# A change to a kernel

A Trainium2 kernel in raw Bass. Each change is traced through the code before it is run; then its result is given, and at the end why.

## The inputs

From the reference program:

~~~python
D_MODEL = 1024
BATCH = 1
SEQ = 1024
DEPTH = 1
D_MIX = D_MODEL
D_CONV = D_MIX // 2
CONV_GROUPS = 8
CONV_WIDTH = 31
D_HGRN = D_MIX - D_CONV
HGRN_HEADS = 4
HGRN_HEAD_DIM = D_HGRN // HGRN_HEADS
HGRN_CHUNK = 64
D_IN = 2 * D_CONV + 4 * D_HGRN
PEER_HEADS = 8
PEER_KEY_DIM = 256
PEER_N_KEYS = 128
PEER_N_EXPERTS = PEER_N_KEYS * PEER_N_KEYS
PEER_TOPK = 16
PEER_BLOCK = 128
EPS = 1e-6
kernel_name = "hybrid_conv_hgrn2_peer_block"
_drawn_inputs = setup_inputs
def setup_inputs(seed: int = 0) -> dict:
    key = jax.random.key(seed)
    ks = jax.random.split(key, 16)
    f32 = jnp.float32
    nrm = lambda k, shp, sc: jax.random.normal(k, shp, f32) * sc
    return {
        "x": jax.random.normal(ks[0], (BATCH, SEQ, D_MODEL), f32),
        "norm_mix_g": 1.0 + nrm(ks[1], (DEPTH, D_MODEL), 0.02),
        "w_in": nrm(ks[2], (DEPTH, D_MODEL, D_IN), D_MODEL ** -0.5),
        "conv_w": nrm(ks[3], (DEPTH, CONV_WIDTH, D_CONV), CONV_WIDTH ** -0.5),
        "conv_b": nrm(ks[4], (DEPTH, D_CONV), 0.02),
        "conv_norm_g": 1.0 + nrm(ks[5], (DEPTH, D_CONV), 0.02),
        "conv_norm_b": nrm(ks[6], (DEPTH, D_CONV), 0.02),
        "hgrn_lb_logits": nrm(ks[7], (DEPTH + 1, D_HGRN), 0.1),
        "hgrn_norm_g": 1.0 + nrm(ks[8], (DEPTH, D_HGRN), 0.02),
        "w_out": nrm(ks[9], (DEPTH, D_MIX, D_MODEL), D_MIX ** -0.5),
        "norm_ffn_g": 1.0 + nrm(ks[10], (DEPTH, D_MODEL), 0.02),
        "peer_w_query": nrm(ks[11], (DEPTH, D_MODEL, PEER_HEADS * PEER_KEY_DIM), D_MODEL ** -0.5),
        "peer_sub_keys": nrm(ks[12], (DEPTH, PEER_HEADS, 2, PEER_N_KEYS, PEER_KEY_DIM // 2),
                             (PEER_KEY_DIM // 2) ** -0.5),
        "peer_u": nrm(ks[13], (DEPTH, PEER_N_EXPERTS, D_MODEL), D_MODEL ** -0.5),
        "peer_v": nrm(ks[14], (DEPTH, PEER_N_EXPERTS, D_MODEL), 0.5),
        "final_norm_g": 1.0 + nrm(ks[15], (D_MODEL,), 0.02),
    }
def setup_inputs(seed=0):
    import zlib
    import numpy as np
    out = dict(_drawn_inputs(seed))
    spreads = {}
    factors = {}
    for name, (base, spread) in spreads.items():
        noise = np.random.default_rng([zlib.crc32(name.encode()), seed]).standard_normal(out[name].shape)
        drawn = base * np.exp(spread * noise) if base else spread * noise
        out[name] = __import__('jax').numpy.asarray(drawn.astype(out[name].dtype))
    for name, factor in factors.items():
        out[name] = (out[name] * factor).astype(out[name].dtype)
    return out
~~~

## The kernel

This version passes the check below. Parts that the changes do not touch are left out, as marked.

~~~python
from contextlib import ExitStack
import concourse.bass as bass
from concourse import mybir
from concourse.bass import ds
P = 128
T = 1024
D = 1024
TB = T // P
KC = D // P
HALF = 512
NH = T // HALF
CG = 4
# ... lines 13 to 16 left out
LEVELS = 6
# ... lines 18 to 22 left out
GT = 32
# ... lines 24 to 29 stand in the diff
F32 = mybir.dt.float32
# ... lines 31 to 36 left out
for _name, _n in (("mix_g", KC), ("ffn_g", KC), ("conv_w", CG * TAPS), ("conv_b", CG), ("conv_g", CG),
                  ("conv_nb", CG), ("hgrn_g", CG), ("lb0", CG), ("lb1", CG)):
# ... lines 39 to 44 stand in the diff
    ms_done = sems(f"{label}_ms")
# ... lines 46 to 53 left out
    with block as blk:
        @blk.sync
        def _(sp):
            if load is not None:
                for t in range(TB):
                    sp.dma_start(src[:, t, :], load[t * P:(t + 1) * P, :]).then_inc(loaded[t], 16)
        @blk.scalar
        def _(act):
            for t in range(TB):
                if load is not None:
                    act.wait_ge(loaded[t], 16)
                act.activation(scaled[:, t, :], src[:, t, :], ACT.Square,
                               accum_out=ss[:, t:t + 1]).then_inc(sq_done, 1)
            act.wait_ge(ms_done, 1)
            act.activation(rms, ms, ACT.Sqrt).then_inc(rms_done, 1)
            for k in range(KC):
                act.wait_ge(tp_done, 2 * k + 1)
                act.activation(dst[:, k, 0:HALF], psum[:, (2 * k) % 4, :], ACT.Copy,
                               scale=gain[:, k:k + 1]).then_inc(out_a, 1)
        @blk.vector
        def _(dve):
            dve.wait_ge(sq_done, TB)
            dve.tensor_scalar(ms, ss, 1.0 / D, EPS, ALU.mult, ALU.add).then_inc(ms_done, 1)
            dve.wait_ge(rms_done, 1)
            dve.reciprocal(rstd, rms).then_inc(rstd_done, 1)
            dve.wait_ge(rstd_done, 1)
            for t in range(TB):
                dve.tensor_scalar(scaled[:, t, :], src[:, t, :], rstd[:, t:t + 1], None,
                                  ALU.mult).then_inc(scaled_done, 1)
            for k in range(KC):
                dve.wait_ge(tp_done, 2 * k + 2)
                dve.tensor_scalar(dst[:, k, HALF:T], psum[:, (2 * k + 1) % 4, :], gain[:, k:k + 1], None,
                                  ALU.mult).then_inc(out_v, 1)
        @blk.tensor
        def _(pe):
            for k in range(KC):
                for h, evacuated in ((0, out_a), (1, out_v)):
                    if k == 0:
                        pe.wait_ge(scaled_done, 4 * h + 4)
                    if k >= 2:
                        pe.wait_ge(evacuated, k - 1)
                    for j in range(4):
                        t = 4 * h + j
                        last = pe.transpose(psum[:, (2 * k + h) % 4, j * P:(j + 1) * P],
                                            scaled[:, t, k * P:(k + 1) * P], ident)
                    last.then_inc(tp_done, 1)
def hybrid_block(nc, x, const_f, const_b, const_m, params, w_stream, w_v, w_out, w_q, keys, u_t, v_t,
                 final_g, out, gates):
    top = ExitStack()
    with top:
        def sb(ctx, name, shape, dt):
            return ctx.enter_context(nc.sbuf_tensor(name, shape, dt))
        def sems(name):
            return top.enter_context(nc.semaphore(name))
# ... lines 108 to 111 left out
        cb = sb(top, "cb", [P, P + T], BF16)
        iota128, restart = cb[:, 0:P], cb[:, P:P + T]
# ... lines 114 to 116 left out
        region_y = sb(top, "region_y", [P, 8, T], F32)
        region_x = sb(top, "region_x", [P, 8, T], F32)
# ... lines 119 to 121 left out
        with nc.Block() as blk:
            @blk.sync
            def _(sp):
                sp.dma_start(cf[:, :], const_f).then_inc(const_in, 16)
                sp.dma_start(cb[:, :], const_b).then_inc(const_in, 16)
                sp.dma_start(par[:, :], params).then_inc(const_in, 16)
                sp.wait_ge(const_in, 48)
# ... lines 129 to 141 left out
        with ExitStack() as ctx:
            scores = sb(ctx, "scores", [P, TB, HP, NK], F32)
            with ExitStack() as inner:
                xn2 = sb(inner, "xn2", [P, KC, T], F32)
# ... lines 146 to 150 left out
            with ExitStack() as inner:
                sel_t = sb(inner, "sel_t", [P, 3, T], F32)
# ... lines 153 to 160 left out
def mixer(nc, ctx, sb, sems, psum, xn, y, ident, group_mean, head_mean, restart, const_m, param, lbs,
# ... lines 162 to 164 left out
    logf = sb(ctx, "logf", [P, CG, T], F32)
    key = sb(ctx, "key", [P, CG, T], F32)
    glu = sb(ctx, "glu", [P, CG, PAD + T], F32)
    qry = sb(ctx, "qry", [P, CG, T], F32)
    gte = sb(ctx, "gte", [P, CG, T], F32)
# ... lines 170 to 177 left out
    proj = [sems(f"proj{b}") for b in range(4)]
    proj_out = [sems(f"proj_out{b}") for b in range(4)]
    val_mm = sems("val_mm")
    val_ok = sems("val_ok")
    pad_ok = sems("pad_ok")
    lb_step = sems("lb_step")
    lb_exp = sems("lb_exp")
    f_ok = sems("f_ok")
    ln_ok = sems("ln_ok")
    glu_ok = sems("glu_ok")
    conv = sems("conv")
    F_PAIRS, GATE_PAIRS, A_PAIRS, Q_PAIRS, G_PAIRS = (0, 2), (2, 4), (4, 6), (6, 8), (8, 10)
# ... lines 190 to 200 stand in the diff
        @blk.tensor
        def _(pe):
            def pairs(first, end):
                with pe.Fori(first, end) as pair:
                    for s in range(W_SLOTS):
# ... lines 206 to 212 stand in the diff
                                                 start=(k == 0), stop=(k == KC - 1))
                            last.then_inc(proj[b], 1)
            pairs(F_PAIRS[0], A_PAIRS[1])
# ... lines 216 to 222 stand in the diff
                last.then_inc(val_mm, 1)
# ... lines 224 to 230 stand in the diff
                with act.Fori(*pairs) as pair:
# ... lines 232 to 238 stand in the diff
                return act.activation(key[:, ds(c, 1), h * HALF:(h + 1) * HALF], ps, ACT.Sigmoid, scale=-1.0)
# ... lines 240 to 242 left out
                return lambda ps, c, h: act.activation(buf[:, ds(c, 1), h * HALF:(h + 1) * HALF], ps, ACT.Silu)
# ... lines 244 to 262 stand in the diff
                pool.tensor_scalar(key[:, c, :], key[:, c, :], omlb[:, c:c + 1], 1.0,
                                   ALU.mult, ALU.mult).then_inc(f_ok, 1)
        @blk.vector
# ... lines 266 to 304 stand in the diff
    used = [0]
# ... lines 306 to 318 left out
    LV = LEVELS
    init = sems("hg_init")
    x_sub, x_exp, k_mul, q_mul = sems("x_sub"), sems("x_exp"), sems("k_mul"), sems("q_mul")
    sc_mm, sc_ok = sems("sc_mm"), sems("sc_ok")
    kt_mm, kt_ok = sems("kt_mm"), sems("kt_ok")
    u_mm, s_ok, o_mm, o_ok = sems("u_mm"), sems("s_ok"), sems("o_mm"), sems("o_ok")
    def bank(i):
        return psum[:, i, :].rearrange("p (h t) -> p h t", h=CG)
# ... lines 327 to 341 stand in the diff
                        bs = b_blk[:, hh, :].rearrange("p (s i) -> p s i", i=2 * hs)
                        ref = bs[:, :, hs - 1:hs].to_broadcast([P, P // (2 * hs), 2 * hs])
# ... lines 344 to 375 stand in the diff
                                                        op0=ALU.mult, op1=ALU.add)
                    last.then_inc(s_ok, 1)
        @blk.scalar
        def _(act):
            with act.Fori(0, TB) as n:
# ... lines 381 to 426 stand in the diff
                                             start=True, stop=True)
                        else:
# ... lines 429 to 455 stand in the diff
                                         stop=(c == 1), skip_group_check=True)
                    last.then_inc(o_mm, 1)
# ... lines 458 to 460 left out
    CV = 2 * CG
    mean_mm, mean_ok, sq_ok, ms_mm = sems("cn_mean_mm"), sems("cn_mean_ok"), sems("cn_sq"), sems("cn_ms_mm")
# ... lines 463 to 519 stand in the diff
    wo = sb(ctx, "wo", [P, KC, D], F32)
    wo_in, x_in, o_mm, h_ok = sems("wo_in"), sems("x_in"), sems("wo_mm"), sems("h_ok")
    with nc.Block() as blk:
        @blk.sync
        def _(sp):
            sp.dma_start(wo[:, :, :], w_out.rearrange("(k p) n -> p k n", p=P)).then_inc(wo_in, 16)
            sp.dma_start(h_acc[:, :, :], x.rearrange("(t p) n -> p t n", p=P)).then_inc(x_in, 16)
        @blk.tensor
        def _(pe):
            pe.wait_ge(wo_in, 16)
            for i in range(2 * TB):
                t, h = i // 2, i % 2
                if i >= 8:
                    pe.wait_ge(h_ok, i - 7)
                for k in range(KC):
                    last = pe.matmul(psum[:, i % 8, :], y[:, k, t * P:(t + 1) * P],
                                     wo[:, k, h * HALF:(h + 1) * HALF], start=(k == 0), stop=(k == KC - 1))
                last.then_inc(o_mm, 1)
        @blk.vector
        def _(dve):
            dve.wait_ge(x_in, 16)
            for i in range(2 * TB):
                t, h = i // 2, i % 2
                dve.wait_ge(o_mm, i + 1)
                a = h_acc[:, t, h * HALF:(h + 1) * HALF]
                dve.tensor_tensor(a, a, psum[:, i % 8, :], ALU.add).then_inc(h_ok, 1)
def queries(nc, ctx, sb, sems, psum, xn2, xh, xl, w_q, keys, scores):
    wr = sb(ctx, "wq_ring", [P, 2, D], F32)
    qt = sb(ctx, "qt", [P, 2, T], F32)
# ... lines 549 to 551 left out
    q_mm = [sems(f"q_mm{b}") for b in range(4)]
    q_ok = [sems(f"q_ok{b}") for b in range(4)]
    s_mm = [sems(f"s_mm{b}") for b in range(4)]
    s_ok = [sems(f"s_ok{b}") for b in range(4)]
    hi_ok = sems("xh_ok")
    lo_ok = sems("xl_ok")
# ... lines 558 to 567 stand in the diff
        def _(pe):
            pe.wait_ge(k_in, 16)
            with pe.Fori(0, HP // 2) as pair:
                for s in range(2):
# ... lines 572 to 578 stand in the diff
                                             start=(k == 0), stop=(k == KC - 1))
                        last.then_inc(q_mm[b], 1)
# ... lines 581 to 588 stand in the diff
                                             kt[:, ds(2 * pair + s, 1), :].rearrange("p a n -> p (a n)"),
                                             start=True, stop=True)
                        last.then_inc(s_mm[b], 1)
        @blk.scalar
# ... lines 593 to 600 stand in the diff
                act.activation(xh[:, k, :], xn2[:, k, :], ACT.Copy).then_inc(hi_ok, 1)
# ... lines 602 to 608 stand in the diff
            with dve.Fori(0, HP // 2) as pair:
# ... lines 610 to 616 stand in the diff
def top_experts(nc, ctx, sb, sems, psum, scores, ident, iota16, sel_t):
# ... lines 618 to 632 left out
    sc_in, step, e_ok = sems("tk_in"), sems("tk_step"), sems("tk_e_ok")
    picked, found = sems("tk_picked"), sems("tk_found")
    tp, tp_ok = sems("tk_tp"), sems("tk_tp_ok")
    spare = sb(ctx, "tk_spare", [P, 2], F32)
# ... lines 637 to 651 stand in the diff
        def _(dve):
            with dve.Fori(0, TB) as n:
                done = [0]
# ... lines 655 to 663 stand in the diff
                then(last)
# ... lines 665 to 700 left out
                last.then_inc(picked, 1)
# ... lines 702 to 721 stand in the diff
                        a = hit[:, i, h * TOPK:(h + 1) * TOPK, :]
                        last = pool.tensor_tensor(a, a, idx, ALU.mult)
                last.then_inc(found, 1)
# ... lines 725 to 732 stand in the diff
def dense_gates(nc, ctx, sb, sems, psum, sel_t, iota128, gates):
    RING = 2
    NB = 4
    hot = sb(ctx, "hot", [P, RING, 4, 3, P], BF16)
    glo = sb(ctx, "glo", [P, T], F32)
    ghi = sb(ctx, "ghi", [P, T], BF16)
    tile = sb(ctx, "g_tile", [P, 2, NK, GT], F32)
# ... lines 740 to 755 stand in the diff
                        i2 = sel_t[:, 1, ds(t, 1)]
# ... lines 757 to 760 left out
                                                 ALU.is_equal, ALU.mult)
                    last.then_inc(hot_ok, 1)
        @blk.tensor
# ... lines 764 to 771 stand in the diff
                            last = pe.matmul(psum[:, b, j * P:(j + 1) * P], hot[:, r, j, 0, :],
                                             hot[:, r, j, part, :], start=(part == 1), stop=(part == 2))
                    last.then_inc(g_mm, 1)
        @blk.scalar
# ... lines 776 to 797 stand in the diff
# ... lines 798 to 801 left out
    gt = sb(ctx, "gt", [P, 2, T // GT, CPG, GT], F32)
    ge = sb(ctx, "ge", [P, 4, HALF], F32)
    wh = sb(ctx, "wh", [P, 2, CPG, T], BF16)
    wl = sb(ctx, "wl", [P, 2, CPG, T], BF16)
# ... lines 806 to 815 left out
    def slots(eng, slot):
        slot(0, 0)
        with eng.Fori(0, GROUPS // 2 - 1) as i:
# ... lines 819 to 825 left out
    with nc.Block() as blk:
        @blk.sync
        def _(sp):
            def load_gates(g, par):
                sp.wait_ge(a_w, g * U)
                sp.dma_start(gt[:, par, :, :, :].rearrange("p b c t -> p b (c t)"),
                             gates.rearrange("b p (g n) -> g p b n", g=GROUPS)[ds(g, 1), :, :, :].rearrange(
                                 "g p b n -> (g p) b n")).then_inc(g_in[par], 16)
            def load(stage, table, arrived, split, g, c):
                sp.wait_ge(split, g * CPG + (c + 1))
                sp.dma_start(stage[:, c % 2, :], table[ds(g * CPG + c, 1), :, :].rearrange(
# ... lines 837 to 847 left out
            slots(sp, slot)
# ... lines 849 to 888 left out
        def _(act):
            def split(stage, high, arrived, done, g, c):
                act.wait_ge(arrived[c % 2], g * (8 * CPG) + (16 * (c // 2) + 16))
                act.activation(high, stage[:, c % 2, :], ACT.Copy).then_inc(done, 1)
# ... lines 893 to 911 left out
        def _(pool):
            def low(stage, high, lo, highs, done, g, c):
                pool.wait_ge(highs, g * CPG + (c + 1))
                pool.tensor_tensor(lo, stage[:, c % 2, :], high, ALU.subtract).then_inc(done, 1)
# ... lines 916 to 933 left out
        def _(dve):
            def weigh(g, par):
                dve.wait_ge(g_in[par], (g - par) * 8 + 16)
                for c in range(CPG):
                    for h in range(NH):
                        k = 2 * c + h
                        dve.wait_ge(a_ge, g * U + (k + 1 + FREE_GE))
                        nb = HALF // GT
                        a = ge[:, k % 4, :].rearrange("p (b t) -> p b t", t=GT)
# ... lines 943 to 958 left out
def final_norm(nc, ctx, sb, sems, h_acc, small, final_g, out):
    fg = sb(ctx, "fg", [P, D], F32)
    sq = sb(ctx, "fsq", [P, TB, D], F32)
    g_in, sq_ok, ms_ok, rms_ok, rs_ok = (sems(n) for n in ("fg_in", "f_sq", "f_ms", "f_rms", "f_rs"))
    o_ok = sems("f_out")
    stored = sems("stored")
    ss, ms, rms, rstd = (small[:, TB * i:TB * (i + 1)] for i in range(4))
    with nc.Block() as blk:
        @blk.sync
        def _(sp):
            sp.dma_start(fg[:, :], final_g).then_inc(g_in, 16)
            for t in range(TB):
                sp.wait_ge(o_ok, t + 1)
                sp.dma_start(out[t * P:(t + 1) * P, :], sq[:, t, :]).then_inc(stored, 16)
            sp.wait_ge(stored, 16 * TB)
        @blk.scalar
        def _(act):
            for t in range(TB):
                act.activation(sq[:, t, :], h_acc[:, t, :], ACT.Square, accum_out=ss[:, t:t + 1]).then_inc(sq_ok, 1)
            act.wait_ge(ms_ok, 1)
            act.activation(rms, ms, ACT.Sqrt).then_inc(rms_ok, 1)
        @blk.vector
        def _(dve):
            dve.wait_ge(sq_ok, TB)
            dve.tensor_scalar(ms, ss, 1.0 / D, EPS, ALU.mult, ALU.add).then_inc(ms_ok, 1)
            dve.wait_ge(rms_ok, 1)
            dve.reciprocal(rstd, rms).then_inc(rs_ok, 1)
            dve.wait_ge(rs_ok, 1)
            dve.wait_ge(g_in, 16)
            for t in range(TB):
                dve.scalar_tensor_tensor(out=sq[:, t, :], in0=h_acc[:, t, :], scalar=rstd[:, t:t + 1],
                                         in1=fg[:, :], op0=ALU.mult, op1=ALU.mult).then_inc(o_ok, 1)
def _layout(i):
# ... lines 992 to 999 left out
    restart = np.ones((P, T), f)
# ... lines 1001 to 1008 left out
    cols = lambda v, n: np.asarray(v, f).reshape(n, P).T
# ... lines 1010 to 1012 left out
    conv_w = np.asarray(i["conv_w"])[0].T.reshape(CG, P, TAPS).transpose(1, 0, 2).reshape(P, CG * TAPS)
# ... lines 1014 to 1017 left out
    return {
        "x": c(np.asarray(i["x"]).reshape(T, D)),
# ... lines 1020 to 1032 left out
def kernel(**inputs):
# ... lines 1034 to 1040 left out
    args.append(nc.dram_tensor("out_0_dram", (T, D), F32, kind="ExternalOutput").ap())
    args.append(nc.dram_tensor("gates_dram", (T // GT, P, NK * GT), F32, kind="Internal").ap())
    hybrid_block(nc, *args)
    r = run(nc, [arrays], core_ids=[0])
    return np.asarray(r.results[0]["out_0_dram"]).reshape(1, T, D)
~~~

## The check

Each version is built for the chip and then run in the instruction-level simulator with its race detector on. The run must end, and the outputs must be finite and agree with the reference within bounds. A version can fail by a data race, a semaphore race, a deadlock, NaN or inf, wrong values, a read of memory that it has not written, or a refusal by the build. The simulator fills memory that was never written with NaN and refuses most reads of bytes that still belong to an earlier tile. The race detector takes semaphore waits and drains, with what follows from them, as order. Queue order serves between TensorE's matmuls and transposes, except in the row-tile case below; on another engine it does not order a compute instruction's write after an earlier compute instruction's read, whatever the distance. It also counts as data races, when nothing orders them, two engines on one PSUM bank and 32-partition quadrant, reads included; two matmuls from different row tiles of one tiling mode into one bank and quadrant; and two Pool instructions in which different Q7 cores both read or both write the same 16 partitions, the cores being counted from each operand's start partition. A wait on an engine's compute instruction covers its earlier compute instructions. Most reads of SBUF or PSUM bytes last written under another tensor's name are refused, padding included.

## Change 1, to the kernel above

~~~diff
--- before.py
+++ after.py
@@ -24,6 +24,7 @@
 CPG = 4
 GROUPS = NK // CPG
 EPS = 1e-6
+BASE = 1
 NEG = -3.0e38
 ALU = mybir.AluOpType
 ACT = mybir.ActivationFunctionType
@@ -39,6 +40,9 @@
     PAR[_name] = (_at, _at + _n)
     _at += _n
 NPAR = _at
+def begin(sp, counters):
+    for c in counters:
+        sp.sem_inc(c, BASE)
 def norm_and_transpose(nc, sems, label, src, load, scaled, small, psum, ident, gain, dst, src_gate):
     loaded = [sems(f"{label}_x{t}") for t in range(TB)] if load is not None else None
     sq_done = sems(f"{label}_sq")
@@ -190,11 +194,12 @@
     with nc.Block() as blk:
         @blk.sync
         def _(sp):
+            begin(sp, [*proj, *proj_out, val_mm, val_ok, pad_ok, lb_step, lb_exp, f_ok, ln_ok, conv])
             sp.dma_start(wv, w_v).then_inc(wv_in, 16)
             sp.dma_start(cm[:, :], const_m).then_inc(masks_in, 16)
             with sp.Fori(0, G_PAIRS[1]) as pair:
                 for s in range(W_SLOTS):
-                    sp.wait_ge(proj[2 * s + 1], pair)
+                    sp.wait_ge(proj[2 * s + 1], BASE + pair)
                     sp.dma_start(wr[:, s, :], w_stream[ds(pair * W_SLOTS + s, 1), :, :].rearrange(
                         "a p n -> (a p) n")).then_inc(w_in[s], 16)
             sp.wait_ge(masks_in, 16)
@@ -206,7 +211,7 @@
                         pe.wait_ge(w_in[s], 16 * pair + 16)
                         for h in range(NH):
                             b = 2 * s + h
-                            pe.wait_ge(proj_out[b], pair)
+                            pe.wait_ge(proj_out[b], BASE + pair)
                             for k in range(KC):
                                 last = pe.matmul(psum[:, b, :], wr[:, s, k * P:(k + 1) * P],
                                                  xn[:, k, h * HALF:(h + 1) * HALF],
@@ -216,7 +221,7 @@
             pe.wait_ge(wv_in, 16)
             for t in range(TB):
                 if t >= 4:
-                    pe.wait_ge(val_ok, t - 3)
+                    pe.wait_ge(val_ok, BASE + t - 3)
                 for k in range(KC):
                     last = pe.matmul(psum[:, 4 + t % 4, :], xn[:, k, t * P:(t + 1) * P], wv[:, k, :],
                                      start=(k == 0), stop=(k == KC - 1))
@@ -224,7 +229,7 @@
             pairs(Q_PAIRS[0], G_PAIRS[1])
         @blk.scalar
         def _(act):
-            act.wait_ge(lb_step, 3)
+            act.wait_ge(lb_step, BASE + 3)
             act.activation(tmp[2], tmp[1], ACT.Exp)
             act.activation(tmp[3], tmp[4], ACT.Exp).then_inc(lb_exp, 1)
             def each(pairs, base, body):
@@ -232,7 +237,7 @@
                     for s in range(W_SLOTS):
                         for h in range(NH):
                             b = 2 * s + h
-                            act.wait_ge(proj[b], pair + 1)
+                            act.wait_ge(proj[b], BASE + pair + 1)
                             body(psum[:, b, :], pair * W_SLOTS + (s - W_SLOTS * base), h).then_inc(proj_out[b], 1)
             def forget(ps, c, h):
                 act.activation(logf[:, ds(c, 1), h * HALF:(h + 1) * HALF], ps, ACT.Sigmoid)
@@ -244,19 +249,19 @@
             each(F_PAIRS, F_PAIRS[0], forget)
             each(GATE_PAIRS, GATE_PAIRS[0], gate)
             for c in range(CG):
-                act.wait_ge(f_ok, 2 * c + 1)
+                act.wait_ge(f_ok, BASE + 2 * c + 1)
                 act.activation(logf[:, c, :], logf[:, c, :], ACT.Ln).then_inc(ln_ok, 1)
             for t in range(TB):
-                act.wait_ge(val_mm, t + 1)
+                act.wait_ge(val_mm, BASE + t + 1)
                 act.activation(val[:, t, :], psum[:, 4 + t % 4, :], ACT.Copy).then_inc(val_ok, 1)
             each(Q_PAIRS, Q_PAIRS[0], silu_to(qry))
             each(G_PAIRS, G_PAIRS[0], silu_to(gte))
         @blk.gpsimd
         def _(pool):
             pool.memset(glu[:, :, 0:PAD], 0.0).then_inc(pad_ok, 1)
-            pool.wait_ge(lb_step, 7)
+            pool.wait_ge(lb_step, BASE + 7)
             for b in range(4):
-                pool.wait_ge(proj_out[b], F_PAIRS[1])
+                pool.wait_ge(proj_out[b], BASE + F_PAIRS[1])
             for c in range(CG):
                 pool.tensor_scalar(logf[:, c, :], logf[:, c, :], omlb[:, c:c + 1], lb[:, c:c + 1],
                                    ALU.mult, ALU.add).then_inc(f_ok, 1)
@@ -266,39 +271,39 @@
         def _(dve):
             l0, l1 = param("lb0"), param("lb1")
             dve.tensor_tensor(tmp[0], l0, l1, ALU.max).then_inc(lb_step, 1)
-            dve.wait_ge(lb_step, 1)
+            dve.wait_ge(lb_step, BASE + 1)
             dve.tensor_tensor(tmp[1], l0, tmp[0], ALU.subtract).then_inc(lb_step, 1)
             dve.tensor_tensor(tmp[4], l1, tmp[0], ALU.subtract).then_inc(lb_step, 1)
-            dve.wait_ge(lb_exp, 1)
+            dve.wait_ge(lb_exp, BASE + 1)
             dve.tensor_tensor(tmp[5], tmp[2], tmp[3], ALU.add).then_inc(lb_step, 1)
-            dve.wait_ge(lb_step, 4)
+            dve.wait_ge(lb_step, BASE + 4)
             dve.reciprocal(tmp[0], tmp[5]).then_inc(lb_step, 1)
-            dve.wait_ge(lb_step, 5)
+            dve.wait_ge(lb_step, BASE + 5)
             dve.tensor_tensor(lb, tmp[2], tmp[0], ALU.mult).then_inc(lb_step, 1)
             dve.tensor_tensor(omlb, tmp[3], tmp[0], ALU.mult).then_inc(lb_step, 1)
             for b in range(4):
-                dve.wait_ge(proj_out[b], GATE_PAIRS[1])
+                dve.wait_ge(proj_out[b], BASE + GATE_PAIRS[1])
             with dve.Fori(*A_PAIRS) as pair:
                 for s in range(W_SLOTS):
                     for h in range(NH):
                         b = 2 * s + h
-                        dve.wait_ge(proj[b], pair + 1)
+                        dve.wait_ge(proj[b], BASE + pair + 1)
                         at = glu[:, ds(pair * W_SLOTS + (s - W_SLOTS * A_PAIRS[0]), 1),
                                  PAD + h * HALF:PAD + (h + 1) * HALF].rearrange("p a n -> p (a n)")
                         dve.tensor_tensor(at, at, psum[:, b, :], ALU.mult).then_inc(proj_out[b], 1)
             for c in range(CG):
-                dve.wait_ge(ln_ok, c + 1)
+                dve.wait_ge(ln_ok, BASE + c + 1)
                 dve.tensor_tensor_scan(logf[:, c, :], restart, logf[:, c, :], 0.0, ALU.mult, ALU.add)
-            dve.wait_ge(pad_ok, 1)
+            dve.wait_ge(pad_ok, BASE + 1)
             for b in range(4):
-                dve.wait_ge(proj_out[b], A_PAIRS[1])
+                dve.wait_ge(proj_out[b], BASE + A_PAIRS[1])
             cw, cbias = param("conv_w"), param("conv_b")
             for c in range(CG):
                 dve.tensor_scalar(y[:, c, :], glu[:, c, 0:T], cw[:, c * TAPS:c * TAPS + 1], cbias[:, c:c + 1],
                                   ALU.mult, ALU.add).then_inc(conv, 1)
             with dve.Fori(1, TAPS) as tap:
                 for c in range(CG):
-                    dve.wait_ge(conv, CG * tap + (c + 1 - CG))
+                    dve.wait_ge(conv, BASE + CG * tap + (c + 1 - CG))
                     dve.scalar_tensor_tensor(out=y[:, c, :], in0=glu[:, c, ds(tap, T)],
                                              scalar=cw[:, ds(tap + c * TAPS, 1)], in1=y[:, c, :],
                                              op0=ALU.mult, op1=ALU.add).then_inc(conv, 1)
@@ -327,15 +332,18 @@
     def seg(ap, n):
         return ap.rearrange("p h (s i) -> p h s i", i=n)
     with nc.Block() as blk:
+        @blk.sync
+        def _(sp):
+            begin(sp, [init, x_sub, x_exp, k_mul, q_mul, sc_mm, sc_ok, kt_mm, kt_ok, u_mm, s_ok, o_mm, o_ok])
         @blk.vector
         def _(dve):
             dve.memset(att, 0.0)
             dve.memset(state[0], 0.0).then_inc(init, 1)
-            dve.wait_ge(init, 1)
+            dve.wait_ge(init, BASE + 1)
             with dve.Fori(0, TB) as n:
                 b_blk = logf[:, :, ds(n * P, P)]
                 q_blk = qry[:, :, ds(n * P, P)]
-                dve.wait_ge(sc_mm, n * (LV + 1))
+                dve.wait_ge(sc_mm, BASE + n * (LV + 1))
                 for l in range(LV):
                     hs = CHUNK >> (l + 1)
                     for hh in range(CG):
@@ -344,32 +352,32 @@
                         last = dve.tensor_tensor(lev[l][:, hh, :].rearrange("p (s i) -> p s i", i=2 * hs),
                                                  bs, ref, ALU.subtract)
                     last.then_inc(x_sub, 1)
-                dve.wait_ge(kt_mm, n)
+                dve.wait_ge(kt_mm, BASE + n)
                 bs = seg(b_blk, CHUNK)
                 dve.tensor_tensor(seg(k_end, CHUNK), bs,
                                   bs[:, :, :, CHUNK - 1:CHUNK].to_broadcast([P, CG, P // CHUNK, CHUNK]),
                                   ALU.subtract).then_inc(x_sub, 1)
                 for l in range(LV):
                     hs = CHUNK >> (l + 1)
-                    dve.wait_ge(x_exp, n * (LV + 3) + (l + 1))
+                    dve.wait_ge(x_exp, BASE + n * (LV + 3) + (l + 1))
                     a = seg(lev[l], 2 * hs)[:, :, :, hs:2 * hs]
                     dve.tensor_tensor(a, a, seg(q_blk, 2 * hs)[:, :, :, hs:2 * hs], ALU.mult).then_inc(q_mul, 1)
-                dve.wait_ge(x_exp, n * (LV + 3) + (LV + 2))
+                dve.wait_ge(x_exp, BASE + n * (LV + 3) + (LV + 2))
                 dve.tensor_tensor(q_beg, q_beg, q_blk, ALU.mult).then_inc(q_mul, 1)
-                dve.wait_ge(o_mm, 2 * n)
+                dve.wait_ge(o_mm, BASE + 2 * n)
                 for l in range(LV + 1):
-                    dve.wait_ge(sc_mm, n * (LV + 1) + (l + 1))
-                    dve.wait_ge(sc_ok, n * (LV + 1) + l)
+                    dve.wait_ge(sc_mm, BASE + n * (LV + 1) + (l + 1))
+                    dve.wait_ge(sc_ok, BASE + n * (LV + 1) + l)
                     dve.memset(decay[:, 0:1, 2:3], 0.0)
                     mask = cm[:, l * P:(l + 1) * P].rearrange("p (a t) -> p a t", a=1).to_broadcast([P, CG, P])
                     dve.copy_predicated(att, mask, bank(l % 2)).then_inc(sc_ok, 1)
                 for c in range(2):
-                    dve.wait_ge(u_mm, 2 * n + (c + 1))
-                    dve.wait_ge(s_ok, 2 * n + c)
+                    dve.wait_ge(u_mm, BASE + 2 * n + (c + 1))
+                    dve.wait_ge(s_ok, BASE + 2 * n + c)
                     if c == 0:
-                        dve.wait_ge(x_exp, n * (LV + 3) + (LV + 3))
+                        dve.wait_ge(x_exp, BASE + n * (LV + 3) + (LV + 3))
                     else:
-                        dve.wait_ge(o_mm, 2 * n + 1)
+                        dve.wait_ge(o_mm, BASE + 2 * n + 1)
                     for hh in range(CG):
                         last = dve.scalar_tensor_tensor(out=state[1 - c][:, hh, :], in0=state[c][:, hh, :],
                                                         scalar=decay[:, hh, c:c + 1], in1=bank(3 + c)[:, hh, :],
@@ -381,46 +389,46 @@
                 b_blk = logf[:, :, ds(n * P, P)]
                 for l in range(LV):
                     hs = CHUNK >> (l + 1)
-                    act.wait_ge(x_sub, n * (LV + 1) + (l + 1))
+                    act.wait_ge(x_sub, BASE + n * (LV + 1) + (l + 1))
                     a = seg(lev[l], 2 * hs)
                     act.activation(a[:, :, :, 0:hs], a[:, :, :, 0:hs], ACT.Exp, scale=-1.0)
                     act.activation(a[:, :, :, hs:2 * hs], a[:, :, :, hs:2 * hs], ACT.Exp).then_inc(x_exp, 1)
-                act.wait_ge(x_sub, n * (LV + 1) + (LV + 1))
+                act.wait_ge(x_sub, BASE + n * (LV + 1) + (LV + 1))
                 act.activation(k_end, k_end, ACT.Exp, scale=-1.0).then_inc(x_exp, 1)
-                act.wait_ge(o_mm, 2 * n)
+                act.wait_ge(o_mm, BASE + 2 * n)
                 act.activation(q_beg, b_blk, ACT.Exp).then_inc(x_exp, 1)
-                act.wait_ge(s_ok, 2 * n)
+                act.wait_ge(s_ok, BASE + 2 * n)
                 act.activation(decay[:, :, 0:2], seg(b_blk, CHUNK)[:, :, :, CHUNK - 1], ACT.Exp).then_inc(x_exp, 1)
-                act.wait_ge(kt_mm, n + 1)
-                act.wait_ge(u_mm, 2 * n)
+                act.wait_ge(kt_mm, BASE + n + 1)
+                act.wait_ge(u_mm, BASE + 2 * n)
                 act.activation(k_end_t, bank(2), ACT.Copy).then_inc(kt_ok, 1)
-                act.wait_ge(o_mm, 2 * n + 2)
+                act.wait_ge(o_mm, BASE + 2 * n + 2)
                 act.activation(y[:, 4:8, ds(n * P, P)], bank(5), ACT.Copy).then_inc(o_ok, 1)
         @blk.gpsimd
         def _(pool):
             with pool.Fori(0, TB) as n:
                 kb = key[:, :, ds(n * P, P)]
-                pool.wait_ge(o_mm, 2 * n)
+                pool.wait_ge(o_mm, BASE + 2 * n)
                 pool.tensor_copy(v_blk, val[:, ds(n, 1), :].rearrange("p a (h t) -> p (a h) t", h=CG))
                 pool.tensor_copy(k_blk, kb).then_inc(k_mul, 1)
-                pool.wait_ge(k_mul, n * (LV + 2) + 1)
+                pool.wait_ge(k_mul, BASE + n * (LV + 2) + 1)
                 for l in range(LV):
                     hs = CHUNK >> (l + 1)
-                    pool.wait_ge(x_exp, n * (LV + 3) + (l + 1))
+                    pool.wait_ge(x_exp, BASE + n * (LV + 3) + (l + 1))
                     a = seg(lev[l], 2 * hs)[:, :, :, 0:hs]
                     pool.tensor_tensor(a, a, seg(k_blk, 2 * hs)[:, :, :, 0:hs], ALU.mult).then_inc(k_mul, 1)
-                pool.wait_ge(x_exp, n * (LV + 3) + (LV + 1))
+                pool.wait_ge(x_exp, BASE + n * (LV + 3) + (LV + 1))
                 pool.tensor_tensor(k_end, k_end, k_blk, ALU.mult).then_inc(k_mul, 1)
         @blk.tensor
         def _(pe):
-            pe.wait_ge(init, 1)
+            pe.wait_ge(init, BASE + 1)
             with pe.Fori(0, TB) as n:
                 q_blk = qry[:, :, ds(n * P, P)]
                 for l in range(LV + 1):
                     if l < LV:
-                        pe.wait_ge(q_mul, n * (LV + 1) + (l + 1))
-                        pe.wait_ge(k_mul, n * (LV + 2) + (l + 2))
-                    pe.wait_ge(sc_ok, n * (LV + 1) + max(l - 1, 0))
+                        pe.wait_ge(q_mul, BASE + n * (LV + 1) + (l + 1))
+                        pe.wait_ge(k_mul, BASE + n * (LV + 2) + (l + 2))
+                    pe.wait_ge(sc_ok, BASE + n * (LV + 1) + max(l - 1, 0))
                     for hh in range(CG):
                         if l < LV:
                             last = pe.matmul(bank(l % 2)[:, hh, :], lev[l][:, hh, :], lev[l][:, hh, :],
@@ -429,27 +437,27 @@
                             last = pe.matmul(bank(l % 2)[:, hh, :], k_blk[:, hh, :], q_blk[:, hh, :],
                                              start=True, stop=True)
                     last.then_inc(sc_mm, 1)
-                pe.wait_ge(k_mul, n * (LV + 2) + (LV + 2))
-                pe.wait_ge(kt_ok, n)
+                pe.wait_ge(k_mul, BASE + n * (LV + 2) + (LV + 2))
+                pe.wait_ge(kt_ok, BASE + n)
                 for hh in range(CG):
                     last = pe.transpose(bank(2)[:, hh, :], k_end[:, hh, :], ident)
                 last.then_inc(kt_mm, 1)
-                pe.wait_ge(kt_ok, n + 1)
-                pe.wait_ge(s_ok, 2 * n)
+                pe.wait_ge(kt_ok, BASE + n + 1)
+                pe.wait_ge(s_ok, BASE + 2 * n)
                 for c in range(2):
                     r = slice(c * CHUNK, (c + 1) * CHUNK)
                     for hh in range(CG):
                         last = pe.matmul(bank(3 + c)[:, hh, :], k_end_t[r, hh, :], v_blk[r, hh, :],
                                          start=True, stop=True)
                     last.then_inc(u_mm, 1)
-                pe.wait_ge(sc_ok, n * (LV + 1) + (LV + 1))
-                pe.wait_ge(o_ok, n)
+                pe.wait_ge(sc_ok, BASE + n * (LV + 1) + (LV + 1))
+                pe.wait_ge(o_ok, BASE + n)
                 for hh in range(CG):
                     pe.matmul(bank(5)[:, hh, :], v_blk[:, hh, :], att[:, hh, :], start=(hh == 0), stop=False,
                               skip_group_check=True)
-                pe.wait_ge(q_mul, n * (LV + 1) + (LV + 1))
+                pe.wait_ge(q_mul, BASE + n * (LV + 1) + (LV + 1))
                 for c in range(2):
-                    pe.wait_ge(s_ok, 2 * n + c)
+                    pe.wait_ge(s_ok, BASE + 2 * n + c)
                     for hh in range(CG):
                         last = pe.matmul(bank(5)[:, hh, c * CHUNK:(c + 1) * CHUNK], state[c][:, hh, :],
                                          q_beg[:, hh, c * CHUNK:(c + 1) * CHUNK], start=False,
@@ -463,57 +471,60 @@
     ms_ok, rt_ok, rc_ok, ya_ok = sems("cn_ms_ok"), sems("cn_rt"), sems("cn_rc"), sems("cn_ya")
     mix_done = sems("mix_done")
     with nc.Block() as blk:
+        @blk.sync
+        def _(sp):
+            begin(sp, [mean_mm, mean_ok, sq_ok, ms_mm, ms_ok, rt_ok, rc_ok, ya_ok])
         @blk.tensor
         def _(pe):
             with pe.Fori(0, CV // 4) as i:
                 for j in range(4):
-                    pe.wait_ge(mean_ok, 4 * i)
+                    pe.wait_ge(mean_ok, BASE + 4 * i)
                     pe.matmul(psum[:, j, :], group_mean, yt[:, ds(4 * i + j, 1), :].rearrange("p a n -> p (a n)"),
                               start=True, stop=True).then_inc(mean_mm, 1)
             with pe.Fori(0, N // 4) as i:
                 for j in range(4):
-                    pe.wait_ge(sq_ok, 4 * i + j + 1)
-                    pe.wait_ge(ms_ok, 4 * i)
+                    pe.wait_ge(sq_ok, BASE + 4 * i + j + 1)
+                    pe.wait_ge(ms_ok, BASE + 4 * i)
                     sq = rt[:, ds(4 * i + j, 1), :].rearrange("p a n -> p (a n)")
                     pe.matmul(psum[:, j, :], group_mean, sq, start=True, stop=True)
                     pe.matmul(psum[:, 4 + j, :], head_mean, sq, start=True, stop=True).then_inc(ms_mm, 1)
         @blk.scalar
         def _(act):
             with act.Fori(0, N) as i:
-                act.wait_ge(mean_ok, CV)
+                act.wait_ge(mean_ok, BASE + CV)
                 act.activation(rt[:, ds(i, 1), :], yt[:, ds(i, 1), :], ACT.Square).then_inc(sq_ok, 1)
             with act.Fori(0, N) as i:
-                act.wait_ge(ms_ok, i + 1)
+                act.wait_ge(ms_ok, BASE + i + 1)
                 act.activation(rt[:, ds(i, 1), :], rt[:, ds(i, 1), :], ACT.Sqrt).then_inc(rt_ok, 1)
             g, b = param("conv_g"), param("conv_nb")
             for c in range(CG):
-                act.wait_ge(ya_ok, 2 * c + 2)
+                act.wait_ge(ya_ok, BASE + 2 * c + 2)
                 act.activation(y[:, c, :], y[:, c, :], ACT.Silu, scale=g[:, c:c + 1],
                                bias=b[:, c:c + 1]).then_inc(mix_done, 1)
         @blk.vector
         def _(dve):
             with dve.Fori(0, CV // 4) as i:
                 for j in range(4):
-                    dve.wait_ge(mean_mm, 4 * i + j + 1)
+                    dve.wait_ge(mean_mm, BASE + 4 * i + j + 1)
                     a = yt[:, ds(4 * i + j, 1), :].rearrange("p a n -> p (a n)")
                     dve.tensor_tensor(a, a, psum[:, j, :], ALU.subtract).then_inc(mean_ok, 1)
             for first, base in ((0, 0), (CV // 4, 4)):
                 with dve.Fori(first, first + CV // 4) as i:
                     for j in range(4):
-                        dve.wait_ge(ms_mm, 4 * i + j + 1)
+                        dve.wait_ge(ms_mm, BASE + 4 * i + j + 1)
                         dve.tensor_scalar(rt[:, ds(4 * i + j, 1), :].rearrange("p a n -> p (a n)"),
                                           psum[:, base + j, :], EPS, None, ALU.add).then_inc(ms_ok, 1)
             with dve.Fori(0, N) as i:
-                dve.wait_ge(rt_ok, i + 1)
+                dve.wait_ge(rt_ok, BASE + i + 1)
                 a = rt[:, ds(i, 1), :]
                 dve.reciprocal(a, a).then_inc(rc_ok, 1)
             with dve.Fori(0, N) as i:
-                dve.wait_ge(rc_ok, i + 1)
+                dve.wait_ge(rc_ok, BASE + i + 1)
                 a = yt[:, ds(i, 1), :]
                 dve.tensor_tensor(a, a, rt[:, ds(i, 1), :], ALU.mult).then_inc(ya_ok, 1)
             g = param("hgrn_g")
             for c in range(CG):
-                dve.wait_ge(ya_ok, CV + 2 * c + 2)
+                dve.wait_ge(ya_ok, BASE + CV + 2 * c + 2)
                 dve.scalar_tensor_tensor(out=y[:, CG + c, :], in0=y[:, CG + c, :], scalar=g[:, c:c + 1],
                                          in1=gte[:, c, :], op0=ALU.mult, op1=ALU.mult)
 def project_out(nc, ctx, sb, sems, psum, y, h_acc, x, w_out):
@@ -558,10 +569,11 @@
     with nc.Block() as blk:
         @blk.sync
         def _(sp):
+            begin(sp, [*q_mm, *q_ok, *s_mm, *s_ok, hi_ok])
             sp.dma_start(kt[:, :, :], keys).then_inc(k_in, 16)
             with sp.Fori(0, HP // 2) as pair:
                 for s in range(2):
-                    sp.wait_ge(q_mm[2 * s + 1], pair)
+                    sp.wait_ge(q_mm[2 * s + 1], BASE + pair)
                     sp.dma_start(wr[:, s, :], w_q[ds(pair * 2 + s, 1), :, :].rearrange(
                         "a p n -> (a p) n")).then_inc(w_in[s], 16)
         @blk.tensor
@@ -572,7 +584,7 @@
                     pe.wait_ge(w_in[s], 16 * pair + 16)
                     for h in range(NH):
                         b = 2 * s + h
-                        pe.wait_ge(q_ok[b], pair)
+                        pe.wait_ge(q_ok[b], BASE + pair)
                         for k in range(KC):
                             last = pe.matmul(psum[:, b, :], wr[:, s, k * P:(k + 1) * P],
                                              xn2[:, k, h * HALF:(h + 1) * HALF],
@@ -581,8 +593,8 @@
                 for s in range(2):
                     for h in range(NH):
                         b = 2 * s + h
-                        pe.wait_ge(q_ok[b], pair + 1)
-                        pe.wait_ge(s_ok[b], pair)
+                        pe.wait_ge(q_ok[b], BASE + pair + 1)
+                        pe.wait_ge(s_ok[b], BASE + pair)
                         for j in range(4):
                             last = pe.matmul(psum[:, 4 + b, j * P:(j + 1) * P],
                                              qt[:, s, h * HALF + j * P:h * HALF + (j + 1) * P],
@@ -593,8 +605,8 @@
         def _(act):
             with act.Fori(0, HP // 2) as pair:
                 for b in range(4):
-                    act.wait_ge(q_mm[b], pair + 1)
-                    act.wait_ge(s_mm[b], pair)
+                    act.wait_ge(q_mm[b], BASE + pair + 1)
+                    act.wait_ge(s_mm[b], BASE + pair)
                     act.activation(qt[:, b // 2, (b % 2) * HALF:(b % 2 + 1) * HALF], psum[:, b, :],
                                    ACT.Copy).then_inc(q_ok[b], 1)
             for k in range(KC):
@@ -602,7 +614,7 @@
         @blk.gpsimd
         def _(pool):
             for k in range(KC):
-                pool.wait_ge(hi_ok, k + 1)
+                pool.wait_ge(hi_ok, BASE + k + 1)
                 pool.tensor_tensor(xl[:, k, :], xn2[:, k, :], xh[:, k, :], ALU.subtract).then_inc(lo_ok, 1)
         @blk.vector
         def _(dve):
@@ -610,7 +622,7 @@
                 for s in range(2):
                     for h in range(NH):
                         b = 2 * s + h
-                        dve.wait_ge(s_mm[b], pair + 1)
+                        dve.wait_ge(s_mm[b], BASE + pair + 1)
                         dve.tensor_copy(scores[:, 4 * h:4 * h + 4, ds(2 * pair + s, 1), :].rearrange(
                             "p t a n -> p t (a n)"),
                             psum[:, 4 + b, :].rearrange("p (t n) -> p t n", t=4)).then_inc(s_ok[b], 1)
@@ -637,15 +649,18 @@
     STEPS = 16
     EXP_IN = 12
     with nc.Block() as blk:
+        @blk.sync
+        def _(sp):
+            begin(sp, [sc_in, step, e_ok, picked, found, tp, tp_ok])
         @blk.scalar
         def _(act):
             with act.Fori(0, TB) as n:
-                act.wait_ge(step, STEPS * n + 0)
+                act.wait_ge(step, BASE + STEPS * n + 0)
                 act.activation(sc[:, :, :], scores[:, ds(n, 1), :, :].rearrange("p a h n -> p (a h) n"),
                                ACT.Copy).then_inc(sc_in, 1)
-                act.wait_ge(step, STEPS * n + EXP_IN)
+                act.wait_ge(step, BASE + STEPS * n + EXP_IN)
                 act.activation(ex[:, :, :], ex[:, :, :], ACT.Exp).then_inc(e_ok, 1)
-                act.wait_ge(tp, n + 1)
+                act.wait_ge(tp, BASE + n + 1)
                 act.activation(sel_t[:, :, ds(n * P, P)], psum[:, 0, 0:3 * P].rearrange("p (a t) -> p a t", a=3),
                                ACT.Copy).then_inc(tp_ok, 1)
         @blk.vector
@@ -655,9 +670,9 @@
                 def then(ins):
                     done[0] += 1
                     ins.then_inc(step, 1)
-                    dve.wait_ge(step, STEPS * n + done[0])
+                    dve.wait_ge(step, BASE + STEPS * n + done[0])
                     dve.memset(spare[:, 0:1], 0.0)
-                dve.wait_ge(sc_in, n + 1)
+                dve.wait_ge(sc_in, BASE + n + 1)
                 dve.memset(spare[:, 1:2], 0.0)
                 for h in range(HP):
                     last = dve.max(best[:, h, 0:8], sc[:, h, :])
@@ -702,20 +717,20 @@
                 then(dve.tensor_tensor(ex[:, :, :], tops[:, :, :],
                                        tops[:, :, 0:1].to_broadcast([P, HEADS, TOPK]), ALU.subtract))
                 assert done[0] == EXP_IN
-                dve.wait_ge(e_ok, n + 1)
+                dve.wait_ge(e_ok, BASE + n + 1)
                 then(dve.reduce_sum(es[:, 0, :], ex[:, :, :], AX.X))
                 then(dve.reciprocal(es[:, 1, :], es[:, 0, :]))
-                dve.wait_ge(tp, n)
+                dve.wait_ge(tp, BASE + n)
                 then(dve.tensor_tensor(sel[:, 2, :].rearrange("p (h k) -> p h k", h=HEADS), ex[:, :, :],
                                        es[:, 1, :].rearrange("p (h a) -> p h a", a=1).to_broadcast(
                                            [P, HEADS, TOPK]), ALU.mult))
-                dve.wait_ge(found, n + 1)
+                dve.wait_ge(found, BASE + n + 1)
                 then(dve.reduce_sum(sel[:, 0:2, :], hit[:, :, :, :], AX.X))
                 assert done[0] == STEPS
         @blk.gpsimd
         def _(pool):
             with pool.Fori(0, TB) as n:
-                pool.wait_ge(picked, n + 1)
+                pool.wait_ge(picked, BASE + n + 1)
                 for i in range(2):
                     for h in range(HEADS):
                         idx = bidf[:, 2 * h + i:2 * h + i + 1, :].to_broadcast([P, TOPK, TOPK])
@@ -725,8 +740,8 @@
         @blk.tensor
         def _(pe):
             with pe.Fori(0, TB) as n:
-                pe.wait_ge(step, STEPS * n + STEPS)
-                pe.wait_ge(tp_ok, n)
+                pe.wait_ge(step, BASE + STEPS * n + STEPS)
+                pe.wait_ge(tp_ok, BASE + n)
                 for i in range(3):
                     last = pe.transpose(psum[:, 0, i * P:(i + 1) * P], sel[:, i, :], ident)
                 last.then_inc(tp, 1)
@@ -740,16 +755,17 @@
     Q = GT // 4
     pre, hot_ok, g_mm, g_ok = sems("g_pre"), sems("hot_ok"), sems("g_mm"), sems("g_ok")
     g_st = [sems(f"g_st{i}") for i in range(2)]
+    free = [sems(f"g_free{i}") for i in range(2)]
     with nc.Block() as blk:
         @blk.vector
         def _(dve):
             dve.tensor_copy(ghi[:, :], sel_t[:, 2, :]).then_inc(pre, 1)
-            dve.wait_ge(pre, 1)
+            dve.wait_ge(pre, BASE + 1)
             dve.tensor_tensor(glo[:, :], sel_t[:, 2, :], ghi[:, :], ALU.subtract).then_inc(pre, 1)
-            dve.wait_ge(pre, 2)
+            dve.wait_ge(pre, BASE + 2)
             with dve.Fori(0, T // (4 * RING)) as i:
                 for r in range(RING):
-                    dve.wait_ge(g_mm, RING * i)
+                    dve.wait_ge(g_mm, BASE + RING * i)
                     for j in range(4):
                         t = i * (4 * RING) + (4 * r + j)
                         i1 = sel_t[:, 0, ds(t, 1)]
@@ -764,8 +780,8 @@
         def _(pe):
             with pe.Fori(0, T // (4 * NB)) as i:
                 for b in range(NB):
-                    pe.wait_ge(hot_ok, NB * i + b + 1)
-                    pe.wait_ge(g_ok, NB * i)
+                    pe.wait_ge(hot_ok, BASE + NB * i + b + 1)
+                    pe.wait_ge(g_ok, BASE + NB * i)
                     r = b % RING
                     for j in range(4):
                         for part in (1, 2):
@@ -776,22 +792,23 @@
         def _(act):
             with act.Fori(0, T // (2 * GT)) as i:
                 for u in range(2):
-                    act.wait_ge(g_st[u], 16 * i)
+                    act.wait_ge(free[u], BASE + i)
                     for q in range(Q):
                         b = q % NB
-                        act.wait_ge(g_mm, 2 * Q * i + u * Q + q + 1)
+                        act.wait_ge(g_mm, BASE + 2 * Q * i + u * Q + q + 1)
                         act.activation(tile[:, u, :, 4 * q:4 * q + 4].rearrange("p c t -> p t c"),
                                        psum[:, b, :].rearrange("p (t c) -> p t c", t=4),
                                        ACT.Copy).then_inc(g_ok, 1)
         @blk.sync
         def _(sp):
+            begin(sp, [pre, hot_ok, g_mm, g_ok, *free])
             with sp.Fori(0, T // (2 * GT)) as i:
                 for u in range(2):
-                    sp.wait_ge(g_ok, 2 * Q * i + (u + 1) * Q)
+                    sp.wait_ge(g_ok, BASE + 2 * Q * i + (u + 1) * Q)
                     sp.dma_start(gates[ds(2 * i + u, 1), :, :].rearrange("a p n -> (a p) n"),
                                  tile[:, u, :, :].rearrange("p c t -> p (c t)")).then_inc(g_st[u], 16)
-            for u in range(2):
-                sp.wait_ge(g_st[u], 16 * T // (2 * GT))
+                    sp.wait_ge(g_st[u], 16 * i + 16)
+                    sp.sem_inc(free[u], 1)
 def experts(nc, ctx, sb, sems, psum, xh, xl, h_acc, u_t, v_t, gates):
     uf = sb(ctx, "uf", [P, 2, D], F32)
     vf = sb(ctx, "vf", [P, 2, D], F32)
~~~

### Trace

**Step 1. The hunks in order.**
- `BASE = 1`, and `begin(sp, counters)`, one `sp.sem_inc(c, 1)` per semaphore on the sync engine.
- Projection block: `begin` over `proj`, `proj_out`, `val_mm`, `val_ok`, `pad_ok`, `lb_step`, `lb_exp`, `f_ok`, `ln_ok`, `conv`, with BASE added to their waits.
- Recurrence block: a new sync body with `begin` over 13 semaphores, `init` to `o_ok`, with waits shifted.
- Norm block (`cn_*`): a new sync body with `begin` over `mean_mm, mean_ok, sq_ok, ms_mm, ms_ok, rt_ok, rc_ok, ya_ok`, with waits shifted.
- `queries`: `begin` over `q_mm`, `q_ok`, `s_mm`, `s_ok`, `hi_ok`.
- `top_experts`: `begin` over `sc_in, step, e_ok, picked, found, tp, tp_ok`.
- `dense_gates`: `begin` over `pre, hot_ok, g_mm, g_ok, *free`. Two `free` semaphores replace act's wait on `g_st`, and sync now waits after each store.

No buffer, bank, shape or operand changes.

**Step 2. What to test.** Each shifted semaphore now has two incrementing engines, sync and its old producer. A wait for BASE+k is well defined if the begin increment is ordered before the producer's later ones, or if the wait cannot be met without it. Is that so everywhere?

**Step 3. Projection block.** Sync issues every `begin` increment before its DMAs. PE's first act is `pe.wait_ge(w_in[s], 16 * pair + 16)`, on a DMA issued after them, so every PE increment follows all the begins. Act reaches `proj[b] >= 2` through PE, so its `proj_out`, `ln_ok` and `val_ok` increments follow too. Pool's `f_ok` comes after `proj_out >= 3`.

Before that point, DVE increments `lb_step` once and waits for 2, which needs that increment and the begin. The next two follow the wait, and act's 4 needs all four, because the next DVE increment waits for `lb_exp >= 2`. `lb_exp` and `pad_ok` each have one producer increment and a wait of 2, so both parts are needed. `conv` starts after `proj_out` waits. This block closes.

**Step 4. Recurrence block, n=0.** DVE waits `init >= 2`, which needs both. Then `sc_mm >= 1` can only be the begin, since PE's first `sc_mm` needs `q_mul >= 2` from DVE later. That begin stands after those of `x_sub, x_exp, k_mul, q_mul`, so DVE's and then act's increments of `x_sub`, `q_mul` and `x_exp` are ordered. Pool's `o_mm >= 1` is again only the begin, and it covers `k_mul`. DVE also waits `o_mm >= 1` before its first `sc_ok` and `s_ok`.

PE passes `sc_ok >= 1` and `kt_ok >= 1` before `kt_mm`, `s_ok >= 1` before `u_mm`, and `o_ok >= 1` before `o_mm`. Act's `kt_ok` follows `o_mm >= 1`, and its `o_ok` follows PE's `o_mm`, hence the last begin. Trips n=3 and n=7 inherit this order; at n=7 act's `o_mm` wait is 1+16=17, the begin plus 16 PE increments. The list order carries the block.

**Step 5. Norm block, the mean part.** PE's `mean_ok >= 1` at i=0 is the begin, because DVE's first `mean_ok` needs `mean_mm >= 2`. The begin of `mean_mm` precedes it. At i=1 PE waits for 5, the begin and four DVE increments. Act's `act.wait_ge(mean_ok, BASE + CV)` is 9, the begin and all eight. No fault so far.

**Step 6. Norm block, `sq_ok`.** After that wait act runs

`act.activation(rt[:, ds(i, 1), :], yt[:, ds(i, 1), :], ACT.Square).then_inc(sq_ok, 1)`

in a loop of N with no other wait to take. Its knowledge of sync is the begin of `mean_ok`. The begin of `sq_ok` stands after that one in the list, so nothing orders it before act's increments. Do PE or DVE carry it over? PE's waits up to there are on `mean_ok` only, and DVE's on `mean_mm` only, so neither does.

PE waits `sq_ok >= 2` for i=0, j=0. The value 2 comes from the begin plus Square 0, or from Square 0 plus Square 1 with the begin still pending. Act's second increment waits for nobody, unlike the single-increment cases of step 3. For j=3 the value 5 is likewise begin plus four, or five Squares. By the time of PE's next wait, `ms_ok >= 1`, the begin has happened, but the first wait has already been met ambiguously.

**Step 7. Does data go wrong?** Without the begin, a wait of k+1 means k+1 act increments, more than the k needed. The Squares before it are complete, so values stay right and no deadlock follows. What remains is a wait that increments from two engines, mutually unordered, can meet.

**Step 8. The same flaw further on.** Act increments `rt_ok` after `ms_ok >= 2`. That chain passes through PE's `ms_ok >= 1`, which covers begins only up to `ms_ok`; `rt_ok` comes later in the list. DVE's `rt_ok >= 2` has two ways to be met. DVE's `rc_ok` increments run against its own begin too: `rt_ok >= 1 + N` at the last trip covers only the begin of `rt_ok`. `ya_ok` is last of all, with several increments before any wait that needs its begin.

**Step 9. `queries`.** `pe.wait_ge(k_in, 16)` hangs on a DMA issued after all begins, and act, DVE and Pool follow through PE. `hi_ok` comes after act's `q_mm` waits. Ordered.

**Step 10. `top_experts`, n=0.** Act's `step >= 1` can only be the begin, for DVE needs `sc_in >= 2`. `e_ok`, `picked` and `found` have one producer increment before a wait of 2 that gates the next round, so both parts are needed. DVE's `tp >= 1` is only the begin, and PE's `tp_ok >= 1` the same. Closed.

**Step 11. `dense_gates`.** `pre` runs 2, then 3, both forced. DVE's `g_mm >= 1` is the begin and covers `hot_ok`; PE's `g_ok >= 1` covers `g_mm`. Act's `free[u] >= 1` is the begin. At i=1 act needs 2, given by `sp.sem_inc(free[u], 1)` after `g_st[u] >= 16`. At the last trip, i=15, sync waits `g_st[u] >= 256`, which equals the removed final wait. Store u=0 completes while act may fill u=1, so there is no cycle.

**Step 12. Weighing.** Arithmetic, data order and progress hold everywhere on the printed lines. The norm block is different: `sq_ok` is met first, then `rt_ok`, `rc_ok` and `ya_ok`, each with a begin that nothing orders against a producer that runs ahead. The missing order exists on every schedule even if sync is early in practice. The forecast is a semaphore race, first on `cn_sq`.

Verdict before the run: it fails with a semaphore race (chance of passing: 10 in 100).

### Result

The version failed with a semaphore race.

~~~text
SemaphoreRace: PE (I-1606) waits for semaphore $153 cn_sq >= 2, which can be met by SP (I-1540) (incremented it to 1), Activation (I-1670) (incremented it to 2) and also by Activation (I-1670) (incremented it to 2), Activation (I-1670) (incremented it to 3): on hardware the wait may pass after either.
~~~

## Trying a fix

Step 6 found it: PE's wait cn_sq >= 2 accepts SP's begin plus one Square, or two Squares, from Activation. Putting mean_ok last in the begin list orders every begin before PE starts. It also covers rt_ok, rc_ok and ya_ok from step 8.

~~~diff
--- before.py
+++ after.py
@@ -474,5 +474,5 @@
         @blk.sync
         def _(sp):
-            begin(sp, [mean_mm, mean_ok, sq_ok, ms_mm, ms_ok, rt_ok, rc_ok, ya_ok])
+            begin(sp, [sq_ok, ms_mm, ms_ok, rt_ok, rc_ok, ya_ok, mean_mm, mean_ok])
         @blk.tensor
         def _(pe):
~~~

At i=0 PE's mean_ok >= 1 can only be the begin, since DVE needs mean_mm >= 2 first. That begin now follows the other seven. DVE inherits the order through mean_mm, and Activation through mean_ok >= 9, so every producer follows its begin. No count, space or new wait changes. The remaining risk is a race in queries, top_experts or dense_gates that this one hid; recounting their printed waits shows none. Chance of passing: 92 in 100.

The patched version passed the check.

The run confirms that the reordered list closes the `cn_sq` race and that the check finds no other fault; the patched version was not run on a chip. The patch cures the fault, since sync's order and PE's first wait together now put every begin in this block before its counter's first producer increment. It gives up PE's freedom to start after only two begins. No part of the change is lost.

## Why change 1 failed

The deciding rule is that of a wait for at least a count: an increment that the wait did not count, but that could meet it in place of one it counted, must be ordered after that wait or after the increments it counted. If the wait counts two Squares, the begin is ordered after neither. Before the change act alone raised `sq_ok`, and its own order protected the wait.

By the code's arithmetic only the checker objects. Either way Square 0 is done, and a late begin only makes PE wait for an extra Square. No run shows it on a chip.

The trace in hindsight. Step 6 decided it, naming the very wait and both increment sets.

Step 2 says "Each shifted semaphore now has two incrementing engines"; `proj_out` has three, since sync, act and DVE all increment it, and the two `free` semaphores have one, since only sync raises them, by `begin` and by `sp.sem_inc(free[u], 1)`.

Step 6 says "For j=3 the value 5 is likewise begin plus four, or five Squares". PE has by then passed `ms_ok >= 1` at j=0, which only sync's begin can meet and which follows the begin of `sq_ok`. So only the begin plus four Squares remains.

Step 8's second faults, in `rt_ok`, `rc_ok` and `ya_ok`, were not named by any run. The patched version lacks them, because their begins now precede that of `mean_ok`, for which PE waits first. The message settles `sq_ok` alone; the closures found in the other blocks agree with the passing run, which left those blocks unaltered.

To carry over. When a base increment from another engine is added to counters, check for each wait that the producer is ordered after that increment, or cannot reach the waited value without it, or that the waiting engine is itself already ordered after it. A list's order by itself protects only the counters up to the last one whose begin the producer or the waiter is known to follow, directly or through other engines.
